# A change to a kernel

A Trainium2 kernel in Tile. Each change is traced through the code before it is run; then its result is given, and at the end why.

## The inputs

From the reference program:

~~~python
D_MODEL = 1024
BATCH = 1
SEQ = 512
DEPTH = 1
HGRN_HEADS = 8
HGRN_DK = 128
HGRN_DV = D_MODEL // HGRN_HEADS
HGRN_KEY_WIDTH = HGRN_HEADS * HGRN_DK
HGRN_WIDTH = HGRN_HEADS * HGRN_DV
HGRN_CHUNK = 64
HYENA_WIDTH = D_MODEL
HYENA_SHORT = 3
HYENA_BANDS = 16
HYENA_EMB = 1 + 2 * HYENA_BANDS
HYENA_FILTER_HIDDEN = 64
HYENA_MIN_DECAY = -math.log(1e-2) / 1.5
HYENA_MAX_DECAY = -math.log(1e-2) / 0.3
PEER_HEADS = 8
PEER_NKEYS = 128
PEER_EXPERTS = PEER_NKEYS * PEER_NKEYS
PEER_QDIM = 256
PEER_TOPK = 16
PEER_TOKEN_BLOCK = 128
N_BRANCHES = 2
IN_SPLITS = (HGRN_KEY_WIDTH, 2 * HGRN_KEY_WIDTH, 3 * HGRN_KEY_WIDTH,
             3 * HGRN_KEY_WIDTH + HGRN_WIDTH, 3 * HGRN_KEY_WIDTH + 2 * HGRN_WIDTH,
             3 * HGRN_KEY_WIDTH + 2 * HGRN_WIDTH + 3 * HYENA_WIDTH)
IN_COLS = 3 * HGRN_KEY_WIDTH + 2 * HGRN_WIDTH + 3 * HYENA_WIDTH + N_BRANCHES * D_MODEL
RMS_EPS = 1e-6
kernel_name = "hgrn2_hyena_peer_hybrid_block"
~~~

The reference program's inputs, by name, type and shape:

~~~text
x: float32 [1, 512, 1024]
norm_mix_g: float32 [1, 1024]
w_in: float32 [1, 1024, 10240]
hgrn_lb_logits: float32 [2, 1024]
hgrn_norm_g: float32 [1, 128]
hyena_conv_w: float32 [1, 3, 3072]
hyena_conv_b: float32 [1, 3072]
filt_w1: float32 [1, 33, 64]
filt_b1: float32 [1, 64]
filt_freq1: float32 [1, 64]
filt_w2: float32 [1, 64, 64]
filt_b2: float32 [1, 64]
filt_freq2: float32 [1, 64]
filt_w3: float32 [1, 64, 2048]
filt_decay: float32 [1, 2048]
hyena_bias: float32 [1, 1024]
w_branch_a: float32 [1, 1024, 1024]
w_branch_b: float32 [1, 1024, 1024]
w_out: float32 [1, 1024, 1024]
norm_ffn_g: float32 [1, 1024]
peer_w_q: float32 [1, 1024, 2048]
peer_subkeys: float32 [1, 8, 2, 128, 128]
peer_u: float32 [1, 16384, 1024]
peer_v: float32 [1, 16384, 1024]
norm_final_g: float32 [1024]
~~~

## The kernel

This version passes the check below. Parts that the changes do not touch are left out, as marked.

~~~python
import math
from contextlib import ExitStack
from itertools import islice
import numpy as np
import concourse.bass as bass
import concourse.tile as tile
from concourse import mybir
F32 = mybir.dt.float32
F32R = mybir.dt.float32r
I32 = mybir.dt.int32
U32 = mybir.dt.uint32
U8 = mybir.dt.uint8
BF16 = mybir.dt.bfloat16
AF = mybir.ActivationFunctionType
ALU = mybir.AluOpType
AX = mybir.AxisListType
PSUM = bass.MemoryType.PSUM
DRAM = bass.MemoryType.DRAM
P = 128
L = 512
D = 1024
KB = D // P
TB = L // P
HEADS = 8
NK = 128
TOPK = 16
EPS = 1e-6
LEVELS = (128, 64, 32, 16, 8, 4, 2)
PAIRS = [(a, b) for a in range(TOPK) for b in range(TOPK) if (a + 1) * (b + 1) <= TOPK]
NPAIR = len(PAIRS)
NEG = -3.0e38
VEC = {}
# ... lines 33 to 38 left out
NVEC = _o
_c2 = (np.array([2 * math.pi - 6.28125], np.float32).view(np.uint32) & np.uint32(0xFFFFF000)).view(np.float32)[0]
TWO_PI = (6.28125, float(_c2), float(2 * math.pi - 6.28125 - float(_c2)))
PI_IN = float(np.float32(3.1415925))
class Ctx:
    pass
def weave(main, fill, per):
    spent = 0.0
    for c in main:
        spent += c or 0.0
        while spent >= per:
            spent -= per
            next(fill, None)
    for _ in fill:
        pass
def mixed(main, fill, n):
    for i, c in enumerate(main):
        yield c
        if i % n == n - 1:
            next(fill, None)
    yield from fill
def run(gen):
    for _ in gen:
        pass
def split(nc, hi, lo, src, eng=None):
    nc.scalar.copy(hi, src)
    return (eng or nc.vector).tensor_sub(lo, src, hi).ins
def mm3(nc, out, terms, stop=True):
    n = len(terms)
    for i, ((ah, al), (bh, bl)) in enumerate(terms):
        nc.tensor.matmul(out, ah, bh, start=(i == 0), stop=False)
        nc.tensor.matmul(out, ah, bl, start=False, stop=False)
        nc.tensor.matmul(out, al, bh, start=False, stop=(stop and i == n - 1))
def vcol(C, name, i=0, n=1):
    o, w = VEC[name]
    return C.vec[:, o + i : o + i + n]
def log_table(C, after=None):
    if after is None:
        return C.nc.scalar.preload_act_table_set("natural_log_exp_and_others").ins
    with C.tc.issue_after(after):
        return C.nc.scalar.preload_act_table_set("natural_log_exp_and_others").ins
def rstd_from(C, out, ms, scale):
    C.nc.scalar.activation(out, ms, AF.Ln, scale=scale, bias=C.eps)
    C.nc.scalar.activation(out, out, AF.Exp, scale=-0.5)
def load_w(C, src, shape, tag="", eng=None):
    nc = C.nc
    raw = C.wraw.tile(shape, F32, name="wraw" + tag)
    nc.sync.dma_start(raw, src)
    hi = C.whi.tile(shape, F32R, name="whi" + tag)
    lo = C.whi.tile(shape, F32R, name="wlo" + tag)
    split(nc, hi, lo, raw, eng)
    return hi, lo
def proj(C, src, xh, xl, eng=None):
    hi, lo = load_w(C, src, [P, KB, P], eng=eng)
    ps = C.ps_mm.tile([P, L], F32, name="ps_mm")
    mm3(C.nc, ps, [((hi[:, k], lo[:, k]), (xh[:, k], xl[:, k])) for k in range(KB)])
    return ps
def block_kernel(tc, a, stop=None):
    nc = tc.nc
    with ExitStack() as ctx:
        const = ctx.enter_context(tc.tile_pool(name="const", bufs=1))
        ident = const.tile([P, P], F32, name="ident")
        ones = const.tile([P, P], F32, name="ones")
        nc.vector.memset(ones, 1.0)
        vec = const.tile([P, NVEC], F32, name="vec")
        nc.scalar.dma_start(vec, a["vec"])
        nc.scalar.dma_start(ident, a["ident"])
        epsc = const.tile([P, 1], F32, name="epsc")
        nc.vector.memset(epsc, EPS)
        C = Ctx()
        C.nc, C.tc, C.a, C.ident, C.ones, C.vec, C.eps, C.stop = nc, tc, a, ident, ones, vec, epsc, stop
        C.outer = ctx
        dp = ctx.enter_context(tc.tile_pool(name="dram", bufs=1, space=DRAM))
        C.Gd = dp.tile([12, P, P * 32], F32, name="Gd")
        C.hd = dp.tile([L, D], F32, name="hd")
        C.kept = dp.tile([KEPT, P, ND], F32, name="kept")
        mh, ml = mixer(C)
        with ExitStack() as pctx:
            peer(C, pctx, mh, ml)
def mixer(C):
    nc, tc, a = C.nc, C.tc, C.a
    wctx = C.wctx = ExitStack()
    C.wraw = wctx.enter_context(tc.tile_pool(name="wraw", bufs=3))
    C.whi = wctx.enter_context(tc.tile_pool(name="whi", bufs=2))
    C.ps_mm = wctx.enter_context(tc.tile_pool(name="ps_mm", bufs=3, space=PSUM))
    C.ps_x = wctx.enter_context(tc.tile_pool(name="ps_x", bufs=5, space=PSUM))
    xctx = ExitStack()
    xp = xctx.enter_context(tc.tile_pool(name="xp", bufs=1))
    xh = xp.tile([P, KB, L], F32R, name="xh")
    xl = xp.tile([P, KB, L], F32R, name="xl")
    with tc.tile_pool(name="norm", bufs=1) as np_, tc.tile_pool(name="norm2", bufs=3) as n2:
        xT = np_.tile([P, KB, L], F32, name="xT")
        ss = C.ps_x.tile([P, L], F32, name="ps_x")
        for k in range(KB):
            nc.sync.dma_start(xT[:, k], a["xT"][:, k])
            sq = n2.tile([P, L], F32, name="sq")
            nc.scalar.activation(sq, xT[:, k], AF.Square)
            nc.tensor.matmul(ss, C.ones, sq, start=(k == 0), stop=(k == KB - 1))
        rs = np_.tile([P, L], F32, name="rs")
        rstd_from(C, rs, ss, 1.0 / D)
        for k in range(KB):
            xn = n2.tile([P, L], F32, name="xn")
# ... lines 141 to 143 left out
    branch = rctx.enter_context(tc.tile_pool(name="branch", bufs=1, side="right"))
    C.yb = mg = branch.tile([P, KB, L], F32, name="yb")
# ... lines 146 to 149 left out
    with tc.tile_pool(name="gb", bufs=1) as cp, tc.tile_pool(name="gw", bufs=4) as w2:
        yh = cp.tile([P, KB, L], F32R, name="yh")
        yl = cp.tile([P, KB, L], F32R, name="yl")
# ... lines 153 to 155 left out
        for db in range(KB + 2):
            if db < KB:
                ps = proj(C, a["w_in"][72 + db], xh, xl)
                gt = w2.tile([P, L], F32, name="gt")
# ... lines 160 to 164 left out
    ap = rctx.enter_context(tc.tile_pool(name="branch_a", bufs=1, side="right"))
    ya = ap.tile([P, KB, L], F32, name="ya")
    ga = ap.tile([P, KB, L], F32, name="ga")
# ... lines 168 to 171 left out
    with tc.tile_pool(name="yah", bufs=1, side="right") as yp:
        yh = yp.tile([P, KB, L], F32R, name="yah")
        yl = yp.tile([P, KB, L], F32R, name="yal")
# ... lines 175 to 180 left out
        wo = C.wo = C.woctx.enter_context(tc.tile_pool(name="wo", bufs=1))
        mh = wo.tile([P, KB, L], F32R, name="mgh")
        ml = wo.tile([P, KB, L], F32R, name="mgl")
        C.wos = []
        w2 = C.woctx.enter_context(tc.tile_pool(name="gwa", bufs=2))
        for db in range(KB):
            ps = proj(C, a["w_a"][db], yh, yl)
            t = w2.tile([P, L], F32, name="gt")
# ... lines 189 to 195 left out
def load_wo(C, pool, c):
    nc = C.nc
    if c % 2 == 0:
        C.wos.append((pool.tile([P, KB, 2 * P], F32R, name=f"woh{c}"), pool.tile([P, KB, 2 * P], F32R, name=f"wol{c}")))
    hi, lo = C.wos[c // 2]
    o = (c % 2) * P
    raw = C.wraw.tile([P, KB, P], F32, name="wraw")
    nc.sync.dma_start(raw, C.a["w_o"][c])
    split(nc, hi[:, :, o : o + P], lo[:, :, o : o + P], raw, nc.gpsimd if c % 2 else None)
def reverse(ap):
    step, n = ap.ap[1]
    return bass.AP(ap.tensor, ap.offset + step * (n - 1), [ap.ap[0], [-step, n]])
def hyena(C, ctx, xh, xl):
    nc, tc, a = C.nc, C.tc, C.a
    cp = ctx.enter_context(tc.tile_pool(name="hyc", bufs=1))
    w2 = ctx.enter_context(tc.tile_pool(name="hyw", bufs=2))
    HC = 256
    FH = 64
    NJ = HC // P
    H = L // 2
    def conv(dst, blk):
        ps = proj(C, a["w_in"][40 + blk], xh, xl, nc.gpsimd if blk % 2 else None)
        nc.scalar.activation(dst, ps, AF.Identity, scale=vcol(C, "cw1", blk), bias=vcol(C, "cb", blk))
        nc.vector.scalar_tensor_tensor(dst[:, 1:], ps[:, : L - 1], vcol(C, "cw0", blk), dst[:, 1:], op0=ALU.mult, op1=ALU.add)
        nc.vector.scalar_tensor_tensor(dst[:, : L - 1], ps[:, 1:], vcol(C, "cw2", blk), dst[:, : L - 1], op0=ALU.mult, op1=ALU.add)
    dft = {}
    hid2 = cp.tile([FH, L], F32, name="hid2")
    alt = cp.tile([1, H + 2], F32R, name="alt")
    altc = cp.tile([P, 1], F32R, name="altc")
    def setup(once):
        for name, w in (("ce", H + 2), ("so", H), ("co", H), ("se", H), ("coT", H), ("soT", H + 2)):
            hi = cp.tile([P, 2, w], F32R, name=name + "h")
            lo = cp.tile([P, 2, w], F32R, name=name + "l")
            for t in range(2):
                raw = once.tile([P, L], F32, name="dftraw", tag="ow", bufs=3)[:, :w]
# ... lines 231 to 233 left out
        raw = once.tile([P, L], F32, name="dftraw", tag="ow", bufs=3)
# ... lines 235 to 238 left out
        zT = w2.tile([P, L], F32, name="zT", tag="x1")[:33]
        nc.scalar.dma_start(zT, a["zT"])
        fw1 = once.tile([33, FH], F32, name="fw1")
        nc.scalar.dma_start(fw1, a["f_w1"])
        fw2 = once.tile([FH, FH], F32, name="fw2")
        nc.scalar.dma_start(fw2, a["f_w2"])
        def sine_layer(dst, ps, b, q):
            arg = once.tile([P, L], F32, name="arg", tag="ow", bufs=3)[:FH]
            kf = once.tile([P, L], F32, name="kf", tag="ow", bufs=3)[:FH]
            nc.vector.tensor_scalar(arg, ps, vcol(C, b)[:FH], vcol(C, q)[:FH], op0=ALU.add, op1=ALU.mult)
            MAGIC = 1.5 * 2.0**23
            nc.vector.tensor_scalar(kf, arg, 1.0 / (2 * math.pi), MAGIC, op0=ALU.mult, op1=ALU.add)
            nc.vector.tensor_scalar(kf, kf, -MAGIC, None, op0=ALU.add)
            for c in TWO_PI:
                nc.vector.scalar_tensor_tensor(arg, kf, -c, arg, op0=ALU.mult, op1=ALU.add)
            nc.vector.tensor_scalar(arg, arg, PI_IN, -PI_IN, op0=ALU.min, op1=ALU.max)
            nc.scalar.activation(dst, arg, AF.Sin)
        hid1 = w2.tile([P, L], F32, name="hid1", tag="vv")[:FH]
        ps = C.ps_x.tile([P, L], F32, name="ps_x")
        nc.tensor.matmul(ps[:FH], fw1, zT, start=True, stop=True)
        sine_layer(hid1, ps[:FH], "f_b1", "f_q1")
        ps = C.ps_x.tile([P, L], F32, name="ps_x")
        nc.tensor.matmul(ps[:FH], fw2, hid1, start=True, stop=True)
        sine_layer(hid2, ps[:FH], "f_b2", "f_q2")
    def ft(dst, mat, fb, src, mid=None):
        mh, ml = dft[mat]
        sl = slice(fb * P, fb * P + P)
        mm3(nc, dst, [((mh[:, t, sl], ml[:, t, sl]), (src[0][:, t], src[1][:, t])) for t in range(2)], stop=mid is None)
        if mid is not None:
            nc.tensor.matmul(dst, alt[:, sl], mid[0], start=False, stop=False)
            nc.tensor.matmul(dst, alt[:, sl], mid[1], start=False, stop=True)
    def nyquist(dst, src, mid):
        for t in range(2):
            nc.tensor.matmul(dst, altc, src[0][:, t], start=(t == 0), stop=False)
            nc.tensor.matmul(dst, altc, src[1][:, t], start=False, stop=False)
        nc.tensor.matmul(dst, alt[:, 0:1], mid[0], start=False, stop=False)
        nc.tensor.matmul(dst, alt[:, 0:1], mid[1], start=False, stop=True)
    def psum(w=HC):
        return C.ps_x.tile([P, L], F32, name="ps_x")[:, :w]
    def hl(pool, shape, name, **kw):
        tag = kw.pop("tag", name)
        return (pool.tile(shape, F32R, name=name + "h", tag=tag + "h", **kw),
                pool.tile(shape, F32R, name=name + "l", tag=tag + "l", **kw))
    for half in range(D // HC):
        x0 = cp.tile([P, NJ, L], F32, name="x0")
        u = cp.tile([P, NJ, L], F32, name="u")
# ... lines 285 to 287 left out
        for j in range(NJ):
            cb = half * NJ + j
            x1 = w2.tile([P, L], F32, name="x1")
            vv = w2.tile([P, L], F32, name="vv")
# ... lines 292 to 295 left out
            sd = w2.tile([P, 2, H], F32, name="sd")
# ... lines 297 to 311 left out
        if half == 0:
            with tc.tile_pool(name="hyo", bufs=1, side="right") as once:
                setup(once)
        fw3 = w2.tile([FH, 2, HC], F32, name="fw3", bufs=1)
        nc.scalar.dma_start(fw3, a["f_w3"].rearrange("f (d c) -> f d c", d=2)[:, :, half * HC : half * HC + HC])
        decb = w2.tile([P, 2, HC], F32, name="decb", bufs=1)
# ... lines 318 to 321 left out
        pm_ = w2.tile([P, 2, 4, HC], F32, name="pm", bufs=1)
        for t in range(TB):
            win = w2.tile([P, 2, HC], F32, name="win")
# ... lines 325 to 340 left out
        for q in range(2):
            fh, fl = hl(cp, [P, 4, HC], f"f{q}")
            for o, op in ((0, ALU.add), (2, ALU.subtract)):
                t_ = w2.tile([P, 2, HC], F32, name="fold")
# ... lines 345 to 349 left out
        for fb in range(4):
# ... lines 351 to 353 left out
            k_ = cp.tile([P, HC], F32, name=f"kA{fb}")
# ... lines 355 to 361 left out
            k_ = cp.tile([P, HC], F32, name=f"kB{fb}")
            nc.scalar.mul(k_, ps, 2.0 / 1024)
            kB.append(k_)
        kN = w2.tile([1, HC], F32, name="kN", bufs=1)
# ... lines 366 to 370 left out
        for fb in range(4):
# ... lines 372 to 376 left out
            t1 = w2.tile([P, HC], F32, name="t1")
            t2 = w2.tile([P, HC], F32, name="t2")
# ... lines 379 to 382 left out
            t3 = w2.tile([P, HC], F32, name="t3", tag="t1")
            t4 = w2.tile([P, HC], F32, name="t4", tag="t2")
# ... lines 385 to 390 left out
        yn = w2.tile([1, HC], F32, name="yn", bufs=1)
        nc.vector.tensor_mul(yn, un[:1], kN)
        YN = hl(cp, [1, HC], "YN", tag="fm0")
        split(nc, YN[0], YN[1], yn)
        for j in range(NJ):
# ... lines 396 to 411 left out
            y = w2.tile([P, L], F32, name="yconv")
            ya_ = w2.tile([P, H], F32, name="yodd")
# ... lines 414 to 419 left out
def hgrn(C, ctx, xh, xl, ya, ga):
    nc, tc, a = C.nc, C.tc, C.a
    cp = ctx.enter_context(tc.tile_pool(name="hgc", bufs=1))
    lb = cp.tile([P, HEADS], F32, name="lb")
    omlb = cp.tile([P, HEADS], F32, name="omlb")
    lbs = cp.tile([P, HEADS], F32, name="lbs")
    mx = cp.tile([P, HEADS], F32, name="lbmx")
    e0 = cp.tile([P, 2, HEADS], F32, name="lbe")
# ... lines 428 to 436 left out
    masks = cp.tile([P, len(LEVELS), P], U8, name="masks")
    with tc.tile_pool(name="mskf", bufs=1) as mp:
        mf = mp.tile([P, len(LEVELS), P], F32, name="mf")
        nc.scalar.dma_start(mf, a["masks"])
        nc.vector.tensor_copy(masks, mf)
    smask = cp.tile([P, L], F32, name="smask")
    nc.scalar.dma_start(smask, a["smask"])
    w1 = ctx.enter_context(tc.tile_pool(name="hgw1", bufs=1))
    w2 = ctx.enter_context(tc.tile_pool(name="hgw", bufs=2))
    def ap(t, off, dims):
        base = t[:]
        return bass.AP(base.tensor, base.offset + off, [base.ap[0]] + dims)
    st = {}
    def project(hd):
        raw = w2.tile([P, 4, L], F32, name="raw")
        for j, blk in enumerate((8 + hd, 16 + hd, hd, 32 + hd)):
            ps = proj(C, a["w_in"][blk], xh, xl, nc.gpsimd if j % 2 else None)
            nc.scalar.copy(raw[:, j], ps)
            yield
        st[hd] = [raw]
    def values(hd):
        ps = proj(C, a["w_in"][24 + hd], xh, xl, nc.gpsimd)
        vT = w1.tile([P, L], F32, name="vT")
        nc.scalar.copy(vT, ps)
        st[hd].append(vT)
    def transposed(hd):
        vT = st[hd].pop()
        pt = C.ps_x.tile([P, L], F32, name="ps_x")
        for t in range(TB):
            nc.tensor.transpose(pt[:, t * P : t * P + P], vT[:, t * P : t * P + P], C.ident)
        vh = w2.tile([P, TB, P], F32, name="vh")
        nc.scalar.copy(vh, pt.rearrange("p (t c) -> p t c", t=TB))
        st[hd].insert(1, vh)
    def gates():
        for db in range(KB):
            ps = proj(C, a["w_in"][64 + db], xh, xl, nc.gpsimd if db % 2 else None)
            nc.scalar.copy(ga[:, db], ps)
            yield
    def sigmoids(hd):
        raw = st[hd][0]
        KQ = w2.tile([P, 3, L], F32, name="KQ")
        sg = w1.tile([P, 2, L], F32, name="sg")
        so = w2.tile([P, 2, L], F32, name="so")
        lf = w1.tile([P, 2, L + 1], F32, name="lf")
# ... lines 481 to 486 left out
        nc.vector.scalar_tensor_tensor(KQ[:, 1], raw[:, 2], omlb[:, hd : hd + 1], so[:, 0], op0=ALU.mult, op1=ALU.mult)
        nc.gpsimd.tensor_mul(so[:, 1], raw[:, 3], so[:, 1])
        st[hd] += [KQ, so, lf]
    def scores(hd):
        raw, vh, KQ, so, lf = st[hd]
        Z = w1.tile([P, 2, L], F32, name="Z")
        nc.vector.tensor_tensor_scan(Z[:, 0], smask, lf[:, 0, 1:], 0.0, op0=ALU.mult, op1=ALU.add)
        nc.vector.tensor_tensor_scan(Z[:, 1], lf[:, 1, :L], smask, 0.0, op0=ALU.add, op1=ALU.mult)
        sct = w2.tile([P, 4, P], F32, name="sct")
        ksum = w1.tile([P, L], F32, name="ksum")
        nc.gpsimd.tensor_add(ksum, KQ[:, 0], KQ[:, 2])
        pd = C.ps_x.tile([P, L], F32, name="ps_x")
        for c in range(4):
            cs = slice(c * P, c * P + P)
            nc.tensor.matmul(pd[:, cs], ksum[:, cs], KQ[:, 1, cs], start=True, stop=True)
        nc.scalar.copy(sct, pd.rearrange("p (c t) -> p c t", c=4))
        yield 2.0
        tot = w1.tile([P, 2, 4], F32, name="tot")
        nc.vector.tensor_copy(tot[:, 0], Z[:, 0, P - 1 :: P])
        nc.vector.tensor_add(tot[:, 1], Z[:, 1, P - 1 :: P], lf[:, 1, P::P])
        edec = w1.tile([P, 2, 4], F32, name="edec")
        nc.scalar.activation(edec, tot, AF.Exp)
        EZ = w1.tile([P, 2, L], F32, name="EZ")
        E0 = w1.tile([P, 2, L], F32, name="E0")
        nc.vector.tensor_tensor(EZ.rearrange("p d (c i) -> p d c i", i=P), tot[:, :, :, None].to_broadcast([P, 2, 4, P]),
                                Z.rearrange("p d (c i) -> p d c i", i=P), op=ALU.subtract)
        nc.scalar.activation(EZ, EZ, AF.Exp)
        nc.scalar.activation(E0, Z, AF.Exp)
        nc.vector.tensor_mul(EZ, KQ[:, 0:2], EZ)
        nc.vector.tensor_mul(E0, KQ[:, 1:3], E0)
        yield 3.5
        S = w1.tile([P, 2, 3, P], F32, name="S")
        for dr in range(2):
            src = EZ[:, 0] if dr == 0 else E0[:, 1]
            pt = C.ps_x.tile([P, L], F32, name="ps_x")
            for j in range(3):
                c = j + dr
                nc.tensor.transpose(pt[:, j * P : j * P + P], src[:, c * P : c * P + P], C.ident)
            KT = w1.tile([P, 3, P], F32, name=f"KT{dr}")
            nc.scalar.copy(KT, pt[:, : 3 * P].rearrange("p (j k) -> p j k", j=3))
            pst = C.ps_x.tile([P, L], F32, name="ps_x")
            for j in range(3):
                c = j + dr
                nc.tensor.matmul(pst[:, j * P : j * P + P], KT[:, j], vh[:, c], start=True, stop=True)
            p3 = pst.rearrange("p (j k) -> p j k", k=P)
            order = (0, 1, 2) if dr == 0 else (2, 1, 0)
            prev = None
            for j in order:
                c = j + dr
                if prev is None:
                    nc.vector.tensor_copy(S[:, dr, j], p3[:, j])
                else:
                    nc.vector.scalar_tensor_tensor(S[:, dr, j], S[:, dr, prev], edec[:, dr, c : c + 1], p3[:, j],
                                                   op0=ALU.mult, op1=ALU.add)
                prev = j
            yield 0.7
        for li, m in enumerate(LEVELS):
            hm, nb = m // 2, L // m
            Dt = w2.tile([P, 2, L], F32, name="Dt")
            KM = w2.tile([P, 2, L], F32, name="KM")
            h5 = lambda t: t.rearrange("p d (n s i) -> p d n s i", s=2, i=hm)
            ref = ap(Z, hm - 1, [[L + 1, 2], [m, nb], [0, hm]])
            z5, d5, k5 = h5(Z), h5(Dt), h5(KM)
            q5 = KQ.rearrange("p d (n s i) -> p d n s i", s=2, i=hm)
# ... lines 551 to 556 left out
            pl = C.ps_x.tile([P, L], F32, name="ps_x")
            for c in range(4):
                cs = slice(c * P, c * P + P)
                nc.tensor.matmul(pl[:, cs], KM[:, 0, cs], KM[:, 1, cs], start=True, stop=True)
            nc.vector.copy_predicated(sct, masks[:, li : li + 1, :].to_broadcast([P, 4, P]),
                                      pl.rearrange("p (c t) -> p c t", c=4))
            yield 3.1
        st[hd] += [sct, S, EZ, E0]
        if hd < HEADS - 1:
            st[hd].append(e.ins)
    def outputs(hd):
        raw, vh, KQ, so, lf, sct, S, EZ, E0 = st[hd]
        po = C.ps_x.tile([P, L], F32, name="ps_x")
        for c in range(4):
            cs = slice(c * P, c * P + P)
            nc.tensor.matmul(po[:, cs], vh[:, c], sct[:, c], start=True, stop=False)
            if c > 0:
                nc.tensor.matmul(po[:, cs], S[:, 0, c - 1], E0[:, 0, cs], start=False, stop=(c == 3))
            if c < 3:
                nc.tensor.matmul(po[:, cs], S[:, 1, c], EZ[:, 1, cs], start=False, stop=True)
        o2 = w1.tile([P, L], F32, name="o2")
        nc.scalar.activation(o2, po, AF.Square)
        st[hd] += [po, o2]
    def normed(hd):
        so, po, o2 = st[hd][3], st[hd][-2], st[hd][-1]
        pm = C.ps_x.tile([P, L], F32, name="ps_x")
        nc.tensor.matmul(pm, C.ones, o2, start=True, stop=True)
        rs = w1.tile([P, L], F32, name="hrs")
        rstd_from(C, rs, pm, 1.0 / P)
        nc.vector.tensor_mul(rs, po, rs)
        nc.vector.scalar_tensor_tensor(ya[:, hd], rs, vcol(C, "hg"), so[:, 1], op0=ALU.mult, op1=ALU.mult)
# ... lines 588 to 591 left out
    transposed(0)
    for hd in range(HEADS):
        last = hd == HEADS - 1
        weave(scores(hd), islice(gate, KB - 2) if last else project(hd + 1), 4.6 if last else 6.0)
        if not last:
            with tc.issue_after(st[hd].pop()):
                sigmoids(hd + 1)
            values(hd + 1)
# ... lines 600 to 602 left out
        normed(hd)
    return gate
def token_rstd(C, pool, src, name):
    nc = C.nc
    junk = pool.tile([P, D], F32, name="junk", bufs=1)
    ms = pool.tile([P, 1], F32, name=name)
    nc.scalar.activation(junk, src, AF.Square, accum_out=ms)
    rstd_from(C, ms, ms, 1.0 / D)
    return ms
GTB = 0
DTB = (1, 2, 3)
ND = len(DTB) * P
T0 = DTB[0] * P
RING = 20
KEPT = 20
LEFT = 3
WHO = ("vva", "vvp")
LAG = 2
GQ = 32
NG = ND // GQ
WEIGHT = 2.2
END = 8
PER = 4.2
LAST = 3
GR = 8
def peer(C, ctx, mh, ml):
    nc, tc, a = C.nc, C.tc, C.a
    cp = ctx.enter_context(tc.tile_pool(name="prc", bufs=1, side="right"))
    xh = cp.tile([P, KB, L], F32R, name="pxh")
    xl = cp.tile([P, KB, L], F32R, name="pxl")
    xg = cp.tile([P, D], F32, name="xg")
    gate = cp.tile([P, TB, P], F32, name="gate")
    eid = cp.tile([P, TB, P], F32, name="eid")
    v16 = cp.tile([P, TB, 16, TOPK], F32, name="v16")
    i16 = cp.tile([P, TB, 16, TOPK], U32, name="i16")
    pio = cp.tile([P, NPAIR], F32, name="pio")
    nc.gpsimd.iota(pio, pattern=[[1, NPAIR]], base=0, channel_multiplier=0, allow_small_or_imprecise_dtypes=True)
    iota = cp.tile([P, P, 4], BF16, name="iota")
    nc.gpsimd.iota(iota, pattern=[[1, P], [0, 4]], base=0, channel_multiplier=0, allow_small_or_imprecise_dtypes=True)
    gidx = cp.tile([P, P], I32, name="gidx")
    gdot = cp.tile([P, P], F32, name="gdot")
    gw = cp.tile([P, P], F32, name="gw")
    queries(C, mh, ml, xh, xl, xg, v16, i16)
    C.wctx.close()
    if C.stop == "mixer":
        return
    rowctx = ExitStack()
    pu = rowctx.enter_context(tc.tile_pool(name="pu", bufs=2))
    ring = rowctx.enter_context(tc.tile_pool(name="ring", bufs=RING + 2))
    ps_a = ctx.enter_context(tc.tile_pool(name="ps_a", bufs=2, space=PSUM))
# ... lines 653 to 655 left out
    def act_row(r):
        raw = pu.tile([P, KB, P], F32, name="uraw", bufs=3)
        nc.sync.dma_start(raw, a["uT"][r])
        uh = pu.tile([P, KB, P], F32R, name="uh")
        ul = pu.tile([P, KB, P], F32R, name="ul")
        anchor[0] = split(nc, uh, ul, raw, nc.gpsimd)
        pa = ps_a.tile([P, 512], F32, name="ps_a")
        mm3(nc, pa[:, :ND], [((uh[:, k], ul[:, k]), (xh[:, k, T0 : T0 + ND], xl[:, k, T0 : T0 + ND])) for k in range(KB)])
        g = ring.tile([P, ND], F32, name="gact")
        last_gelu[0] = nc.scalar.activation(g, pa[:, :ND], AF.Gelu_apprx_tanh).ins
        if r in kept:
            nc.scalar.dma_start(C.kept[kept.index(r)], g)
        else:
            acts[r] = g
    kept = [r for r in range(NK) if (r + 1) * KEPT // NK > r * KEPT // NK]
    todo = [r for r in range(NK) if r not in kept]
    def act_rows():
        for r in kept:
            act_row(r)
            yield
        for _ in range(RING - LEFT):
            act_row(todo.pop(0))
            yield
    with tc.tile_pool(name="slw", bufs=2) as sw, tc.tile_pool(name="gb", bufs=1) as gb, \
            tc.tile_pool(name="go", bufs=3) as go, tc.tile_pool(name="ps_g", bufs=3, space=PSUM) as ps_g:
        def main():
            yield from select(C, sw, DTB[0], v16, i16, gate, eid, pio)
            for k, tb in enumerate(DTB):
                nxt = select(C, sw, DTB[k + 1], v16, i16, gate, eid, pio) if k + 1 < len(DTB) else iter(())
                yield from mixed(gates_out(C, gb, go, ps_g, k, tb, gate, eid, iota), nxt, 3)
        weave(main(), act_rows(), PER)
        if C.stop == "select":
            nc.sync.dma_start(a["dbg2"][:, 0], gate)
            nc.sync.dma_start(a["dbg2"][:, 1], eid)
    pv = rowctx.enter_context(tc.tile_pool(name="pv", bufs=2))
    gp = rowctx.enter_context(tc.tile_pool(name="gp", bufs=3))
    sw = rowctx.enter_context(tc.tile_pool(name="slw2", bufs=1))
    ps_o = ctx.enter_context(tc.tile_pool(name="ps_o", bufs=1, space=PSUM))
    acc = [ps_o.tile([P, 2, 512], F32, name=f"acc{t}") for t in range(len(DTB))]
    gacc = xg
    def gather(tab, j):
        t = gp.tile([P, D], F32, name="grow")
        with tc.issue_after(anchor[0]):
            nc.gpsimd.indirect_dma_start(out=t, out_offset=None, in_=tab,
                                         in_offset=bass.IndirectOffsetOnAxis(ap=gidx[:, j : j + 1], axis=0))
        return t
    def gathered():
        yield from select(C, sw, GTB, v16, i16, gate, eid, pio, 1)
        nc.vector.tensor_copy(gidx, eid[:, GTB])
        for j in range(P):
            t = gather(a["u"], j)
            nc.vector.scalar_tensor_tensor(t, t, 1.0, xg, op0=ALU.mult, op1=ALU.mult, accum_out=gdot[:, j : j + 1])
            yield 1.2
        nc.scalar.activation(gw, gdot, AF.Gelu_apprx_tanh)
        nc.vector.tensor_mul(gw, gw, gate[:, GTB])
        for j in range(P):
            t = gather(a["v"], j)
            if j == 0:
                nc.vector.tensor_scalar(gacc, t, gw[:, 0:1], None, op0=ALU.mult)
            else:
                nc.vector.scalar_tensor_tensor(gacc, t, gw[:, j : j + 1], gacc, op0=ALU.mult, op1=ALU.add)
            yield 1.2
    prep = {}
    def prepare(r):
        raw = pv.tile([P, D], F32, name="vraw")
        nc.sync.dma_start(raw, a["v"][r * P : r * P + P])
        vh = pv.tile([P, D], F32R, name="vh", bufs=LAST)
        vl = pv.tile([P, D], F32R, name="vl", bufs=LAST)
        split(nc, vh, vl, raw)
        if r % GR == 0:
            gt = pv.tile([P, NG, GR * GQ], F32, name="gt")
# ... lines 727 to 729 left out
        if r in kept:
            g = pv.tile([P, ND], F32, name="gkept")
            nc.sync.dma_start(g, C.kept[kept.index(r)])
        else:
            g = acts.pop(r)
        g3 = g.rearrange("p (g t) -> p g t", t=GQ)
        nc.vector.tensor_mul(g3, g3, prep["gt"][:, :, o : o + GQ])
        gh = pv.tile([P, ND], F32R, name="gh", bufs=LAST)
        gl = pv.tile([P, ND], F32R, name="gl", bufs=LAST)
        split(nc, gh, gl, g)
        prep[r] = vh, vl, gh, gl
    def combine(r, ks=range(len(DTB))):
        vh, vl, gh, gl = prep[r]
        for k in ks:
            ts_ = slice(k * P, k * P + P)
            for c in range(2):
                ds_ = slice(c * 512, c * 512 + 512)
                nc.tensor.matmul(acc[k][:, c], gh[:, ts_], vh[:, ds_], start=(r == 0), stop=False)
                nc.tensor.matmul(acc[k][:, c], gh[:, ts_], vl[:, ds_], start=False, stop=False)
                nc.tensor.matmul(acc[k][:, c], gl[:, ts_], vh[:, ds_], start=False, stop=(r == NK - 1))
    def rows():
        act_row(todo.pop(0))
        prepare(0)
        for _ in range(LEFT - 1):
            act_row(todo.pop(0))
        prepare(1)
        n = len(todo)
        for r in range(NK):
            while todo and (n - len(todo)) * (NK - END) < (r + 1) * n:
                act_row(todo.pop(0))
                if not todo:
                    log_table(C, last_gelu[0])
# ... lines 762 to 765 left out
            elif r == NK - 1:
                for k in range(len(DTB)):
                    for q in range(NK - LAST, NK):
                        combine(q, (k,))
            yield 6.0 if r < 2 else WEIGHT
    weave(rows(), gathered(), 1.0)
    rowctx.close()
    with tc.tile_pool(name="fin", bufs=1) as fp, tc.tile_pool(name="fin2", bufs=2) as f2:
        gf = fp.tile([P, D], F32, name="gf")
        nc.scalar.dma_start(gf, a["g_fin"].to_broadcast([P, D]))
        for tb in (GTB,) + DTB:
            ht = f2.tile([P, D], F32, name="ht")
            nc.scalar.dma_start(ht, C.hd[tb * P : tb * P + P])
            nc.vector.tensor_add(ht, ht, gacc if tb == GTB else acc[DTB.index(tb)].rearrange("p c d -> p (c d)"))
            rs = token_rstd(C, f2, ht, "frs")
            nc.vector.scalar_tensor_tensor(ht, ht, rs, gf, op0=ALU.mult, op1=ALU.mult)
            nc.sync.dma_start(a["out"][tb * P : tb * P + P], ht)
def queries(C, mh, ml, xh, xl, xg, v16, i16):
    nc, tc, a = C.nc, C.tc, C.a
    with tc.tile_pool(name="wo4", bufs=1) as w4, tc.tile_pool(name="wo2", bufs=2) as wo2:
        load_wo(C, w4, 6)
        load_wo(C, w4, 7)
        gfn = w4.tile([P, D], F32, name="gfn")
        nc.scalar.dma_start(gfn, a["g_ffn"].to_broadcast([P, D]))
        xns = []
        def turn(tb):
            for half in range(2):
                pt = C.ps_x.tile([P, 512], F32, name="ps_x")
                for j in range(4):
                    k = half * 4 + j
                    nc.tensor.transpose(pt[:, j * P : j * P + P], xns[tb][:, k * P : k * P + P], C.ident)
                ks = slice(half * 4, half * 4 + 4)
                ts_ = slice(tb * P, tb * P + P)
                split(nc, xh[:, ks, ts_], xl[:, ks, ts_], pt.rearrange("p (j t) -> p j t", j=4))
        for tb in range(TB):
            h = wo2.tile([P, D], F32, name="h")
            nc.scalar.dma_start(h, a["x"][tb * P : tb * P + P])
            ts_ = slice(tb * P, tb * P + P)
            for c, (hi, lo) in enumerate(C.wos):
                ps = C.ps_mm.tile([P, L], F32, name="ps_mm")
                mm3(nc, ps[:, :256], [((mh[:, k, ts_], ml[:, k, ts_]), (hi[:, k], lo[:, k])) for k in range(KB)])
                nc.vector.tensor_add(h[:, c * 256 : c * 256 + 256], ps[:, :256], h[:, c * 256 : c * 256 + 256])
            nc.scalar.dma_start(C.hd[ts_], h)
            if C.stop == "mixer":
                nc.scalar.dma_start(a["out"][ts_], h)
            rs = token_rstd(C, wo2, h, "prs")
            xn = xg if tb == GTB else h
            nc.vector.scalar_tensor_tensor(xn, h, rs, gfn, op0=ALU.mult, op1=ALU.mult)
            xns.append(xn)
            if tb:
                turn(tb - 1)
        first = []
        for hp in range(2):
            hi, lo = load_w(C, a["w_q"][hp], [P, KB, P])
            first.append((hi, lo, C.ps_mm.tile([P, L], F32, name="ps_mm")))
        for half in range(2):
            for hp in range(2):
                hi, lo, ps = first[hp]
                ts_ = slice(half * 256, half * 256 + 256)
                mm3(nc, ps[:, ts_], [((hi[:, k], lo[:, k]), (xh[:, k, ts_], xl[:, k, ts_])) for k in range(KB)])
            if half == 0:
                turn(TB - 1)
    C.woctx.close()
    with tc.tile_pool(name="slc", bufs=1) as cp, tc.tile_pool(name="slw0", bufs=2) as w2:
        sk = cp.tile([P, 16, P], F32, name="sk")
        nc.scalar.dma_start(sk, a["skT"])
        def scores(hp, ps):
            qT = w2.tile([P, L], F32, name="qT")
            nc.scalar.copy(qT, ps)
            pt = C.ps_x.tile([P, 512], F32, name="ps_x")
            for tb in range(TB):
                nc.tensor.matmul(pt[:, tb * P : tb * P + P], qT[:, tb * P : tb * P + P], sk[:, hp], start=True, stop=True)
            s = w2.tile([P, TB, P], F32, name="s")
            nc.scalar.copy(s, pt.rearrange("p (t n) -> p t n", t=TB))
            for tb in range(TB):
                top16(C, w2, v16[:, tb, hp], i16[:, tb, hp], s[:, tb])
        for hp in range(16):
            scores(hp, first[hp][2] if hp < 2 else proj(C, a["w_q"][hp], xh, xl, nc.gpsimd if hp % 2 else None))
def pair_groups():
    out, o, aa = [], 0, 0
    while aa < TOPK:
        nb = TOPK // (aa + 1)
        ae = aa
        while ae < TOPK and TOPK // (ae + 1) == nb:
            ae += 1
        out.append((aa, ae - aa, nb, o))
        o += (ae - aa) * nb
        aa = ae
    return out
def select(C, w2, tb, v16, i16, gate, eid, pio, ahead=2):
    nc = C.nc
    i16f = w2.tile([P, 16, TOPK], F32, name="i16f")
    nc.vector.tensor_copy(i16f, i16[:, tb])
    ctop = w2.tile([P, HEADS, TOPK], F32, name="ctop")
    cpos = w2.tile([P, HEADS, TOPK], U32, name="cpos")
    cs = w2.tile([P, HEADS, NPAIR], F32, name="cs")
    ci = w2.tile([P, HEADS, NPAIR], F32, name="ci")
    i1x = w2.tile([P, HEADS, TOPK], F32, name="i1x")
    vv = v16[:, tb].rearrange("p (h q) k -> p h q k", q=2)
    ii = i16f.rearrange("p (h q) k -> p h q k", q=2)
    nc.vector.tensor_scalar(i1x, ii[:, :, 0], 128.0, None, op0=ALU.mult)
    for a0, na, nb, off in pair_groups():
        for dst, x1, x2 in ((cs, vv[:, :, 0], vv[:, :, 1]), (ci, i1x, ii[:, :, 1])):
            nc.vector.tensor_tensor(
                dst[:, :, off : off + na * nb].rearrange("p h (a b) -> p h a b", b=nb),
                x1[:, :, a0 : a0 + na, None].to_broadcast([P, HEADS, na, nb]),
                x2[:, :, None, :nb].to_broadcast([P, HEADS, na, nb]), op=ALU.add)
    yield 2.5
    for hd in range(HEADS):
        top16(C, w2, ctop[:, hd], cpos[:, hd], cs[:, hd])
    yield 5.0
    ex = w2.tile([P, HEADS, TOPK], F32, name="ex")
    sm = w2.tile([P, HEADS], F32, name="sm")
    mx = w2.tile([P, HEADS], F32, name="mx")
    nc.vector.tensor_reduce(mx, ctop, axis=AX.X, op=ALU.max)
    nc.vector.tensor_tensor(ex, ctop, mx[:, :, None].to_broadcast([P, HEADS, TOPK]), op=ALU.subtract)
    nc.scalar.activation(ex, ex, AF.Exp)
    nc.vector.reduce_sum(sm, ex, axis=AX.X)
    nc.vector.reciprocal(sm, sm)
    nc.vector.tensor_tensor(gate[:, tb].rearrange("p (h k) -> p h k", h=HEADS), ex,
                            sm[:, :, None].to_broadcast([P, HEADS, TOPK]), op=ALU.mult)
    cpf = w2.tile([P, HEADS, TOPK], F32, name="cpf")
    nc.vector.tensor_copy(cpf, cpos)
    yield 1.5
    shape = [P, TOPK, NPAIR]
    found = []
    def reduce():
        hd, one = found.pop(0)
        nc.vector.reduce_sum(eid[:, tb, hd * TOPK : hd * TOPK + TOPK], one, axis=AX.X)
    for hd in range(HEADS):
        one = w2.tile(shape, F32, name="one", bufs=ahead + 1)
        nc.vector.tensor_tensor(one, pio[:, None, :].to_broadcast(shape), cpf[:, hd, :, None].to_broadcast(shape),
                                op=ALU.is_equal)
        nc.gpsimd.tensor_mul(one, one, ci[:, hd, None, :].to_broadcast(shape))
        found.append((hd, one))
        if hd >= ahead:
            reduce()
        yield 1.8
    while found:
        reduce()
def gates_out(C, gb, go, ps_g, k, tb, gate, eid, iota):
    nc = C.nc
    i1 = gb.tile([P, P], F32, name="i1")
    i2 = gb.tile([P, P], F32, name="i2")
    ii = gb.tile([P, P], I32, name="ii")
    nc.vector.tensor_copy(ii, eid[:, tb])
    nc.vector.tensor_scalar(ii, ii, 127, None, op0=ALU.bitwise_and)
    nc.vector.tensor_copy(i2, ii)
    nc.vector.tensor_sub(i1, eid[:, tb], i2)
    nc.vector.tensor_scalar(i1, i1, 1.0 / 128, None, op0=ALU.mult)
    tr = gb.tile([P, P // 4, 2, 4], BF16, name="tr")
    tg = gb.tile([P, 3, P], F32, name="tg")
    tp = gb.tile([P, P // 4, 3, 4], BF16, name="tp")
    pt = ps_g.tile([P, 512], F32, name="ps_g")
    for j, src in enumerate((i1, i2, gate[:, tb])):
        nc.tensor.transpose(pt[:, j * P : j * P + P], src, C.ident)
    nc.scalar.copy(tr.rearrange("p b j t -> p j b t"), pt[:, : 2 * P].rearrange("p (j b t) -> p j b t", j=2, t=4))
    left = pt[:, 2 * P : 3 * P]
    for j in range(3):
        nc.scalar.copy(tp[:, :, j], left.rearrange("p (b t) -> p b t", t=4))
        if j < 2:
            nc.vector.tensor_sub(tg[:, 2 * j].rearrange("p (b t) -> p b t", t=4), left.rearrange("p (b t) -> p b t", t=4), tp[:, :, j])
            left = tg[:, 2 * j]
    nc.scalar.copy(tg[:, 1].rearrange("p (b t) -> p b t", t=4), tp[:, :, 1])
    NB = P // 4
    made, prods = {}, {}
    for b in range(NB + LAG + 1):
        if b < NB:
            one = go.tile([P, 2, P, 4], BF16, name="one", bufs=4)
            o2 = go.tile([P, 3, P, 4], BF16, name="o2", bufs=4)
            nc.vector.tensor_tensor(one, iota[:, None].to_broadcast([P, 2, P, 4]),
                                    tr[:, b, :, None, :].to_broadcast([P, 2, P, 4]), op=ALU.is_equal)
            who = WHO[b % len(WHO)]
            n = who.count("v")
            nc.vector.tensor_tensor(o2[:, :n], one[:, 1:2].to_broadcast([P, n, P, 4]),
                                    tp[:, b, :n, None, :].to_broadcast([P, n, P, 4]), op=ALU.mult)
            for j in range(n, 3):
                if who[j] == "p":
                    nc.gpsimd.tensor_mul(o2[:, j], one[:, 1], tp[:, b, j, None, :].to_broadcast([P, P, 4]))
                else:
                    for q in range(4):
                        nc.scalar.activation(o2[:, j, :, q], one[:, 1, :, q], AF.Copy, scale=tg[:, j, b * 4 + q : b * 4 + q + 1])
            made[b] = one, o2
        if LAG <= b < NB + LAG:
            one, o2 = made.pop(b - LAG)
            pg = prods[b - LAG] = ps_g.tile([P, 512], F32, name="ps_g")
            for q in range(4):
                for j in range(3):
                    nc.tensor.matmul(pg[:, q * P : q * P + P], o2[:, j, :, q], one[:, 0, :, q], start=(j == 0), stop=(j == 2))
        if b > LAG:
            g, t0 = divmod((b - LAG - 1) * 4, GQ)
            if t0 == 0:
                Gs = gb.tile([P, P, GQ], F32, name="Gs", bufs=2)
            nc.scalar.copy(Gs[:, :, t0 : t0 + 4].rearrange("p i t -> p t i"), prods.pop(b - LAG - 1).rearrange("p (t i) -> p t i", t=4))
            if t0 + 4 == GQ:
                nc.sync.dma_start(C.Gd[k * (P // GQ) + g], Gs.rearrange("p i t -> p (i t)"))
        yield 0.4
def top16(C, pool, val, idx, src):
    nc = C.nc
    rest = pool.tile(list(src.shape), F32, name="rest", tag=f"rest{src.shape[-1]}")
    nc.vector.max(val[:, 0:8], src)
    nc.vector.max_index(idx[:, 0:8], val[:, 0:8], src)
    nc.vector.match_replace(rest, val[:, 0:8], src, NEG)
    nc.vector.max(val[:, 8:16], rest)
    nc.vector.max_index(idx[:, 8:16], val[:, 8:16], rest)
def constants():
    H = L // 2
    n = np.arange(H)
    def trig(f, k, t):
        return f(2 * np.pi * ((k[None, :] * t[:, None]) % (2 * L)) / (2 * L))
    blk = lambda m: np.ascontiguousarray(m.reshape(2, P, -1).transpose(1, 0, 2), np.float32)
    sign = ((-1.0) ** n)[:, None]
    zero = np.zeros((H, 1))
    c = {"ce": blk(np.concatenate([trig(np.cos, 2 * n, n), sign, zero], 1)), "se": blk(trig(np.sin, 2 * n, n)),
         "co": blk(trig(np.cos, 2 * n + 1, n)), "so": blk(trig(np.sin, 2 * n + 1, n)),
         "coT": blk(trig(np.cos, 2 * n + 1, n).T),
         "soT": blk(np.concatenate([trig(np.sin, 2 * n + 1, n).T, sign, zero], 1)),
         "alt": np.concatenate([sign[:, 0], [1.0, 0.0]])[None].astype(np.float32),
         "altc": sign[:P].astype(np.float32), "ident": np.eye(P, dtype=np.float32)}
    s = np.arange(P)[:, None]
    t = np.arange(P)[None, :]
    masks = np.stack([((s // m) == (t // m)) & ((s % m < m // 2) != (t % m < m // 2)) for m in LEVELS], 1)
    c["masks"] = masks.astype(np.float32)
    sm = np.ones((P, L), np.float32)
    sm[:, ::P] = 0
    c["smask"] = sm
    pos = np.arange(L, dtype=np.float32)
    tt = (pos / np.float32(L - 1)).astype(np.float32)
    bands = np.linspace(1e-4, 15, 16, dtype=np.float32)
    an = (np.float32(2.0 * math.pi / L) * pos[:, None]) * bands[None, :]
    z = np.concatenate([tt[:, None], np.cos(an), -np.sin(an)], -1).astype(np.float32)
    order = np.concatenate([np.arange(H + 1), np.arange(L - 1, H, -1)])
    c["zT"] = np.ascontiguousarray(z[order].T)
    c["_negt"] = np.ascontiguousarray(-tt[order].reshape(TB, P).T)
    ks = np.full((P, 1), 2.0 / 1024, np.float32)
    ks[0] = 1.0 / 1024
    c["_kscale"] = ks
    return c
def layout(inputs):
    A = {k: np.asarray(v) for k, v in inputs.items()}
# ... lines 1006 to 1028 left out
    out["g_fin"] = ca(A["norm_final_g"][None, :])
    vec = np.zeros((P, NVEC), np.float32)
    def put(name, v):
        o, wd = VEC[name]
        v = v.reshape(-1)
        if v.shape[0] == 64:
            vec[:64, o] = v
        else:
            vec[:, o : o + wd] = v.reshape(wd, P).T
    put("g_mix", A["norm_mix_g"][0])
# ... lines 1039 to 1053 left out
    out["vec"] = vec
    return out
def kernel(**inputs):
    import concourse.bacc as bacc
    from concourse.bass_utils import run_bass_kernel_spmd
    arrays = layout(inputs)
    nc = bacc.Bacc("TRN2", target_bir_lowering=False, num_devices=1)
    args = {k: nc.dram_tensor("in_" + k, v.shape, mybir.dt.from_np(v.dtype), kind="ExternalInput").ap()
            for k, v in arrays.items()}
    args["out"] = nc.dram_tensor("out", (L, D), F32, kind="ExternalOutput").ap()
    with tile.TileContext(nc) as tc:
        block_kernel(tc, args)
    r = run_bass_kernel_spmd(nc, [{"in_" + k: v for k, v in arrays.items()}], core_ids=[0])
    return np.asarray(r.results[0]["out"]).reshape(1, L, D)
~~~

## The check

Each version is built for the chip and then run in the instruction-level simulator with its race detector on. The run must end, and the outputs must be finite and agree with the reference within bounds. A version can fail by a data race, a semaphore race, a deadlock, NaN or inf, wrong values, a read of memory that it has not written, or a refusal by the build. The simulator fills memory that was never written with NaN and refuses most reads of bytes that still belong to an earlier tile. Tile gives a tile its slot at its first write; tiles of one tag take their slots in the order in which the code first writes them, while other ready work may be reordered; a deadlock over slots is found when the kernel is built.

## Change 1, to the kernel above

~~~diff
--- before.py
+++ after.py
@@ -635,8 +635,11 @@
     eid = cp.tile([P, TB, P], F32, name="eid")
     v16 = cp.tile([P, TB, 16, TOPK], F32, name="v16")
     i16 = cp.tile([P, TB, 16, TOPK], U32, name="i16")
-    pio = cp.tile([P, NPAIR], F32, name="pio")
-    nc.gpsimd.iota(pio, pattern=[[1, NPAIR]], base=0, channel_multiplier=0, allow_small_or_imprecise_dtypes=True)
+    pio = cp.tile([P, NPAIR, TOPK // 2], BF16, name="pio")
+    with tc.tile_pool(name="pid", bufs=1) as ip:
+        pid = ip.tile([P, NPAIR], F32, name="pid")
+        nc.scalar.dma_start(pid, a["pair"].to_broadcast([P, NPAIR]))
+        nc.vector.tensor_copy(pio, pid[:, :, None].to_broadcast([P, NPAIR, TOPK // 2]))
     iota = cp.tile([P, P, 4], BF16, name="iota")
     nc.gpsimd.iota(iota, pattern=[[1, P], [0, 4]], base=0, channel_multiplier=0, allow_small_or_imprecise_dtypes=True)
     gidx = cp.tile([P, P], I32, name="gidx")
@@ -841,17 +844,20 @@
                 top16(C, w2, v16[:, tb, hp], i16[:, tb, hp], s[:, tb])
         for hp in range(16):
             scores(hp, first[hp][2] if hp < 2 else proj(C, a["w_q"][hp], xh, xl, nc.gpsimd if hp % 2 else None))
-def pair_groups():
-    out, o, aa = [], 0, 0
-    while aa < TOPK:
-        nb = TOPK // (aa + 1)
-        ae = aa
-        while ae < TOPK and TOPK // (ae + 1) == nb:
-            ae += 1
-        out.append((aa, ae - aa, nb, o))
-        o += (ae - aa) * nb
-        aa = ae
-    return out
+def pair_groups(lo, hi, o=0):
+    out = []
+    for aa in range(TOPK):
+        b0, nb = lo // (aa + 1), hi // (aa + 1) - lo // (aa + 1)
+        if out and out[-1][2:4] == [b0, nb]:
+            out[-1][1] += 1
+        elif nb:
+            out.append([aa, 1, b0, nb, o])
+        o += nb
+    return out, o
+FIRST, NFIRST = pair_groups(0, TOPK // 2)
+OTHERS, _ = pair_groups(TOPK // 2, TOPK, NFIRST)
+PAIR_ID = [PAIRS.index((x, y)) for g in (FIRST, OTHERS) for a0, na, b0, nb, _ in g
+           for x in range(a0, a0 + na) for y in range(b0, b0 + nb)]
 def select(C, w2, tb, v16, i16, gate, eid, pio, ahead=2):
     nc = C.nc
     i16f = w2.tile([P, 16, TOPK], F32, name="i16f")
@@ -864,12 +870,12 @@
     vv = v16[:, tb].rearrange("p (h q) k -> p h q k", q=2)
     ii = i16f.rearrange("p (h q) k -> p h q k", q=2)
     nc.vector.tensor_scalar(i1x, ii[:, :, 0], 128.0, None, op0=ALU.mult)
-    for a0, na, nb, off in pair_groups():
-        for dst, x1, x2 in ((cs, vv[:, :, 0], vv[:, :, 1]), (ci, i1x, ii[:, :, 1])):
+    for dst, x1, x2, groups in ((cs, vv[:, :, 0], vv[:, :, 1], pair_groups(0, TOPK)[0]), (ci, i1x, ii[:, :, 1], FIRST + OTHERS)):
+        for a0, na, b0, nb, off in groups:
             nc.vector.tensor_tensor(
                 dst[:, :, off : off + na * nb].rearrange("p h (a b) -> p h a b", b=nb),
                 x1[:, :, a0 : a0 + na, None].to_broadcast([P, HEADS, na, nb]),
-                x2[:, :, None, :nb].to_broadcast([P, HEADS, na, nb]), op=ALU.add)
+                x2[:, :, None, b0 : b0 + nb].to_broadcast([P, HEADS, na, nb]), op=ALU.add)
     yield 2.5
     for hd in range(HEADS):
         top16(C, w2, ctop[:, hd], cpos[:, hd], cs[:, hd])
@@ -884,23 +890,27 @@
     nc.vector.reciprocal(sm, sm)
     nc.vector.tensor_tensor(gate[:, tb].rearrange("p (h k) -> p h k", h=HEADS), ex,
                             sm[:, :, None].to_broadcast([P, HEADS, TOPK]), op=ALU.mult)
-    cpf = w2.tile([P, HEADS, TOPK], F32, name="cpf")
+    cpf = w2.tile([P, HEADS, TOPK], BF16, name="cpf")
     nc.vector.tensor_copy(cpf, cpos)
     yield 1.5
-    shape = [P, TOPK, NPAIR]
     found = []
     def reduce():
-        hd, one = found.pop(0)
-        nc.vector.reduce_sum(eid[:, tb, hd * TOPK : hd * TOPK + TOPK], one, axis=AX.X)
-    for hd in range(HEADS):
-        one = w2.tile(shape, F32, name="one", bufs=ahead + 1)
-        nc.vector.tensor_tensor(one, pio[:, None, :].to_broadcast(shape), cpf[:, hd, :, None].to_broadcast(shape),
-                                op=ALU.is_equal)
-        nc.gpsimd.tensor_mul(one, one, ci[:, hd, None, :].to_broadcast(shape))
-        found.append((hd, one))
-        if hd >= ahead:
-            reduce()
-        yield 1.8
+        out, ex = found.pop(0)
+        nc.vector.reduce_sum(out, ex, axis=AX.X)
+    H2, K2 = 2, TOPK // 2
+    for hd in range(0, HEADS, H2):
+        for k0, n in ((0, NFIRST), (K2, NPAIR)):
+            one = w2.tile([P, H2, NPAIR, K2], BF16, name="one", bufs=2)
+            ex = w2.tile([P, H2, K2, NPAIR], F32, name="exp", bufs=ahead + 1)
+            nc.vector.tensor_tensor(one[:, :, :n], pio[:, None, :n].to_broadcast([P, H2, n, K2]),
+                                    cpf[:, hd : hd + H2, None, k0 : k0 + K2].to_broadcast([P, H2, n, K2]), op=ALU.is_equal)
+            nc.gpsimd.tensor_mul(ex[:, :, :, :n], one[:, :, :n].rearrange("p h j k -> p h k j"),
+                                 ci[:, hd : hd + H2, None, :n].to_broadcast([P, H2, K2, n]))
+            out = eid[:, tb].rearrange("p (h k) -> p h k", k=TOPK)[:, hd : hd + H2, k0 : k0 + K2]
+            found.append((out, ex[:, :, :, :n]))
+            if len(found) > ahead:
+                reduce()
+            yield 0.7 if k0 == 0 else 1.3
     while found:
         reduce()
 def gates_out(C, gb, go, ps_g, k, tb, gate, eid, iota):
@@ -996,6 +1006,7 @@
     z = np.concatenate([tt[:, None], np.cos(an), -np.sin(an)], -1).astype(np.float32)
     order = np.concatenate([np.arange(H + 1), np.arange(L - 1, H, -1)])
     c["zT"] = np.ascontiguousarray(z[order].T)
+    c["pair"] = np.array([PAIR_ID], np.float32)
     c["_negt"] = np.ascontiguousarray(-tt[order].reshape(TB, P).T)
     ks = np.full((P, 1), 2.0 / 1024, np.float32)
     ks[0] = 1.0 / 1024
~~~

### Trace

1. Hunks in order.
- Hunk 1: `pio` becomes `[P, NPAIR, TOPK // 2]` BF16. It is filled through `pid`, a DMA of `a["pair"]` and a vector copy; the iota is gone.
- Hunk 2: `pair_groups(lo, hi, o)` gains a column start `b0`. New module names are `FIRST`, `NFIRST`, `OTHERS` and `PAIR_ID`.
- Hunk 3: in `select`, `cs` keeps one order and `ci` takes `FIRST + OTHERS`.
- Hunk 4: `cpf` becomes BF16. `one` is `[P, 2, 50, 8]` BF16 with two buffers, and a new tag `exp` is `[P, 2, 8, 50]` F32 with `ahead + 1` buffers. The loop goes over head pairs and rank halves.
- Hunk 5: `c["pair"]` is added to the constants.

2. Do the groups cover the pairs? `pair_groups(0, 8)` has widths 8,4,2,2,1,1,1,1 and then zeros, so NFIRST = 20. The entries are [0,1,0,8,0], [1,1,0,4,8], [2,2,0,2,12], [4,4,0,1,16]. `pair_groups(8, 16, 20)` gives aa=0: b0=8, nb=8; aa=1: 4,4; aa=2: 2,3; aa=3: 2,2; aa=4: 1,2; aa=5..7: 1,1; aa=8..15: 0,1. That sums to 8+4+3+2+2+3+8 = 30, ending at 50 = NPAIR (16+8+5+4+3+2+2+2+8). The largest column is 8+8 = 16, inside TOPK. Every column of `ci` is written.

3. Do ids match positions? `cs` uses `pair_groups(0, TOPK)[0]`, which is row-major and so the order of `PAIRS`; `cpos` is an index into that. `PAIR_ID[j]` is the `PAIRS` index of the pair in `ci` column j, with x outer and y inner, as the `(a b)` rearrangement writes it. The comparison therefore selects the right `ci` value.

4. Can ranks 0..7 lie outside the first 20 columns? A pair (a, b) is dominated by (a+1)(b+1)-1 others, so 0-based rank at most 7 needs (a+1)(b+1) <= 8, which is `b < 8 // (a + 1)`: exactly `FIRST`. Exact ties aside, the shortened half loses nothing. Ids up to 49 and 0/1 flags are exact in BF16; products up to 16383 stay in F32.

5. Shapes. `pio[:, None, :n]` is [P,1,n,8], broadcast to [P,2,n,8]. `cpf[:, hd:hd+2, None, k0:k0+8]` is [P,2,1,8]. The Pool multiply reads `one` as "p h k j", four dimensions, in SBUF, against `ci` [P,2,1,n]; no PSUM is touched. The reduction [P,2,8,n] to [P,2,8] matches `out`. Four head pairs times two halves fill all 128 columns of `eid`. The name `ex` is rebound only after the softmax use, under tag `exp`, so the tags do not mix.

6. Do the slots deadlock? With ahead=2, `exp` has three slots. Trip 0 leaves found=1, trip 1 leaves 2, trip 2 leaves 3 > 2 and reduces tile 0; trip 3 takes that slot. The last trip leaves two, drained by `while found`. With ahead=1 there are two slots: trip 1 reduces tile 0 and trip 2 reuses its slot. `one` frees after each multiply. The yields remain 3+8 = 11.

7. Is `pid` written before read? Its DMA is emitted before the copy, and Tile orders them. Whether `layout` passes on `pair` is in lines left out.

8. Space in the first selection phase, bytes per partition. `prc`: xh and xl 32768, xg 4096, gate and eid 4096, v16 and i16 8192, pio 800, iota 1024, gidx/gdot/gw 1536: 52512. `pu`: 3×4096 + 4×4096 = 28672. `ring`: 22×1536 = 33792. `slw`: small tags 1024+512+512+1600+1600+512+512+32+32+256+224 = 6816, doubled 13632, plus one 3200 and exp 9600: 26432. `gb`: 1536+512+1536+768+32768 = 37120. `go`: 8192+12288 = 20480. The sum is 199008 plus `const`, about 2 KiB. This fits under about 208 KiB.

9. Space in the row phase. `pu`, `ring`, `pv`, `gp`, `slw2` and `prc` are open together, since `rowctx.close()` comes only after `weave(rows(), gathered(), 1.0)`.
- `pu` + `ring`: 62464.
- `pv`: vraw 8192, vh 12288, vl 12288, gt 12×256×4×2 = 24576, gkept 3072, gh 4608, gl 4608: 69632.
- `gp`: 3×4096 = 12288.
- `slw2` (bufs=1, ahead=1): 6816 + one 2×1600 + exp 2×3200 = 16416.
- `prc`: 52512.

The sum is 213312. `const` adds ident 512, ones 512, epsc 32: 214368, and `vec` on top.

10. Does the same count agree with the passing code? There `slw2` was 7072 (cpf 512) + 2×3200 = 13472 and `prc` 51936 (pio 224). The row phase was 62464+69632+12288+13472+51936 = 209792, plus 1056 = 210848 plus `vec`. That leaves about 2000 bytes for `vec`, whose visible names take some hundreds of bytes, so the passing version fits narrowly. The change adds 3200 - 256 + 576 = 3520 bytes.

11. Is the limit right? The Trainium skill's SBUF page gives 224 KiB active less 16 KiB of descriptor scratch, about 208 KiB usable on trn2. The kernel issues indirect DMAs on GpSimd, which need that scratch. After the change 214368 exceeds about 208 KiB by about 1376 before counting `vec`. Dropping all padding (pio, rest50 and the like) recovers under 100 bytes. The left-out lines in `prepare` could only add tiles.

12. Weighing. The arithmetic, ids, slots and ordering close. The row phase exceeds SBUF by over 1.3 KiB on every schedule, because `exp` keeps the old 3200-byte slots while `one` adds 3200 more. The forecast is a build refusal for lack of SBUF space; the remaining doubt is the exact usable limit.

Verdict before the run: the build refuses it (chance of passing: 13 in 100).

### Result

The version was refused by the build.

~~~text
ValueError: Not enough space for pool "slw2" with 16.03125 kb per partition, max_allocated=0 in MemoryType.SB. There was 13.96875 kb per partition left
  Pool allocated at kernel.py:695
  line 1076, in kernel: block_kernel(tc, args)
  line 98, in block_kernel: with ExitStack() as ctx:
~~~

## Trying a fix

Steps 9 and 11 found it: `slw2` needs 16416 bytes, the message's 16.03125 kb, against 14304 left (13.96875 kb), so 2112 are missing. `ahead=0` in `gathered` removes one 3200-byte `exp` slot; giving `one` a single buffer would recover only 1600.

~~~diff
--- before.py
+++ after.py
@@ -704,5 +704,5 @@
         return t
     def gathered():
-        yield from select(C, sw, GTB, v16, i16, gate, eid, pio, 1)
+        yield from select(C, sw, GTB, v16, i16, gate, eid, pio, 0)
         nc.vector.tensor_copy(gidx, eid[:, GTB])
         for j in range(P):
~~~

`slw2` falls to 13216 bytes, leaving 1088 of the 14304 free. With `ahead=0`, each trip appends one entry and reduces it at once, so the single `exp` slot is free before the next trip writes it, and no wait cycle arises. No pool in SBUF opens after `slw2` in that phase. The remaining risk is a fault hidden behind the refusal, such as the mixed BF16 and F32 Pool multiply or an exact tie in the scores. Chance of passing: 88 in 100.

The patched version passed the check.

The run confirms that one `exp` slot fewer in `gathered` lets the build and the check pass; the patched version was not run on a chip. The patch cures the fault for the check: the space is really released. It gives up the overlap, in that call alone, of a Pool multiply into `ex` with the preceding head pair's or half's reduction. Giving `gp` two buffers would free 4096 bytes, but no run tested that.

## Why change 1 failed

Pools open together must fit the partition at once; the refusal gives the size asked for and the size left, and the pool sizes follow from the code. `slw2` opens last in `rowctx`, so it meets the shortage. Before the change only the margin protected these lines: 1408 bytes were to spare, and the change takes 3520, 2944 in `slw2` and 576 in `prc`.

On a chip. The build refuses this version, so no program exists and nothing reaches a chip.

The trace in hindsight. Step 9 decided it, by placing the shortage in the row phase with the right size for `slw2`. Steps 8 and 10 recount correctly.

One remark in step 11 is false: "Dropping all padding (pio, rest50 and the like)". The new `pio` is 800 bytes, 25×32, with no padding. Of the tiles whose shapes are printed, only the `rest50` tile with 24 bytes and `epsc` with 28 carry padding there, 52 in all, so the conclusion stands.

The 1376 of step 11, before `vec`, was a lower bound on the shortfall of 2112. With the limit of about 208 KiB, some hundreds of bytes remain for `vec` and anything unseen, which agrees with step 10's guess of some hundreds. Step 7 rested on `layout`, left out; the patched version's pass settles that `pair` arrives, and that ids and ties hold for the check's inputs.

To carry over. When a change splits one work tile into two tags, recompute every pool that the shared function allocates from, at each call's `bufs` and `ahead`, and add the long-lived constants it widens. Compare the growth in each phase with the bytes left in that phase. The number of pools open does not decide it: the first selection phase and the row phase each hold six pools besides `const`, and only the row phase overflows.
